# A change to a kernel

A Trainium2 kernel in Tile. Each change is traced through the code before it is run; then its result is given, and at the end why.

## The inputs

From the reference program:

~~~python
D_MODEL = 1024
BATCH = 1
SEQ = 512
DEPTH = 1
N_HEADS_A = 8
HEAD_DIM_A = 64
N_IDX_HEADS = 16
IDX_DIM = 64
TOPK_MAX = 256
N_HEADS_B = 8
QK_NOPE_DIM = 64
QK_ROPE_DIM = 32
V_DIM_B = 64
Q_LORA = 384
KV_LORA = 256
D_MIX = N_HEADS_A * HEAD_DIM_A + N_HEADS_B * V_DIM_B
D_FF = 2816
ROPE_THETA = 10000.0
EPS = 1e-6
Q_BLOCK = 128
PROJ_SIZES = (
    N_HEADS_A * HEAD_DIM_A,
    HEAD_DIM_A,
    HEAD_DIM_A,
    N_IDX_HEADS * IDX_DIM,
    IDX_DIM,
    N_IDX_HEADS,
    Q_LORA,
    KV_LORA,
    QK_ROPE_DIM,
)
D_PROJ = sum(PROJ_SIZES)
kernel_name = "hybrid_dsa_mla_macaron"
_drawn_inputs = setup_inputs
def setup_inputs(seed: int = 0) -> dict:
    key = jax.random.key(seed)
    ks = jax.random.split(key, 20)
    def w(k, shape, fan_in):
        return jax.random.normal(k, shape, jnp.float32) * (fan_in ** -0.5)
    def gain(k, shape):
        return 1.0 + 0.1 * jax.random.normal(k, shape, jnp.float32)
    L = DEPTH
    return {
        "x": jax.random.normal(ks[0], (BATCH, SEQ, D_MODEL), jnp.float32),
        "g_ffn1": gain(ks[1], (L, D_MODEL)),
        "w1_gate": w(ks[2], (L, D_MODEL, D_FF), D_MODEL),
        "w1_up": w(ks[3], (L, D_MODEL, D_FF), D_MODEL),
        "w1_down": w(ks[4], (L, D_FF, D_MODEL), D_FF),
        "g_mix": gain(ks[5], (L, D_MODEL)),
        "w_in": w(ks[6], (L, D_MODEL, D_PROJ), D_MODEL),
        "g_q_lat": gain(ks[7], (L, Q_LORA)),
        "g_kv_lat": gain(ks[8], (L, KV_LORA)),
        "w_uq": w(ks[9], (L, Q_LORA, N_HEADS_B * (QK_NOPE_DIM + QK_ROPE_DIM)), Q_LORA),
        "w_ukv": w(ks[10], (L, KV_LORA, N_HEADS_B * (QK_NOPE_DIM + V_DIM_B)), KV_LORA),
        "w_out": w(ks[11], (L, D_MIX, D_MODEL), D_MIX),
        "g_ffn2": gain(ks[12], (L, D_MODEL)),
        "w2_gate": w(ks[13], (L, D_MODEL, D_FF), D_MODEL),
        "w2_up": w(ks[14], (L, D_MODEL, D_FF), D_MODEL),
        "w2_down": w(ks[15], (L, D_FF, D_MODEL), D_FF),
        "g_final": gain(ks[16], (D_MODEL,)),
    }
def setup_inputs(seed=0):
    import zlib
    import numpy as np
    out = dict(_drawn_inputs(seed))
    spreads = {}
    factors = {'g_q_lat': 5.571, 'g_kv_lat': 3.918, 'g_ffn2': 3.705}
    for name, (base, spread) in spreads.items():
        noise = np.random.default_rng([zlib.crc32(name.encode()), seed]).standard_normal(out[name].shape)
        drawn = base * np.exp(spread * noise) if base else spread * noise
        out[name] = __import__('jax').numpy.asarray(drawn.astype(out[name].dtype))
    for name, factor in factors.items():
        out[name] = (out[name] * factor).astype(out[name].dtype)
    return out
~~~

## The kernel

This version passes the check below. Parts that the changes do not touch are left out, as marked.

~~~python
from contextlib import ExitStack
import concourse.bass as bass
import concourse.tile as tile
from concourse import mybir
from concourse.masks import make_identity
from concourse._compat import with_exitstack
F32 = mybir.dt.float32
F32R = mybir.dt.float32r
AF = mybir.ActivationFunctionType
ALU = mybir.AluOpType
P = 128
T = 512
D = 1024
ND = D // P
FF = 2816
NF = FF // P
NT = T // P
EPS = 1e-6
NEG = -1.0e30
TAKEN = -3.0e38
TOPK = 128
QA0, KA0, VA0, QI0, KI0, WI0, CQ0, CKV0, KR0 = 0, 512, 576, 640, 1664, 1728, 1744, 2128, 2384
class Kernel:
    def __init__(self, ctx, tc):
        self.tc = tc
        self.nc = tc.nc
        pool = lambda name, **k: ctx.enter_context(tc.tile_pool(name=name, bufs=1, **k))
        self.const = pool("const")
        self.resp = pool("resp")
        self.xp = pool("xp")
        self.rawp = pool("rawp")
        self.whp = pool("whp")
        self.psp = pool("psp", space=bass.MemoryType.PSUM)
        self.n = 0
        self.stream = []
        self.loaded = 0
        self.prepared = 0
    def name(self, s):
        self.n += 1
        return f"{s}_{self.n}"
    def ps(self, tag, bufs):
        return self.psp.tile([P, 512], F32, tag=tag, name=self.name(tag), bufs=bufs)
    def acc(self):
        return self.ps("acc", 4)
    def sc(self):
        return self.ps("sc", 2)
    def tr(self):
        return self.ps("tr", 2)
    def xh(self):
        return self.xp.tile([P, T], F32R, tag="xh", name=self.name("xh"), bufs=8)
    def xl(self):
        return self.xp.tile([P, T], F32R, tag="xl", name=self.name("xl"), bufs=8)
    def raw(self):
        return self.rawp.tile([P, 2048], F32, tag="raw", name=self.name("raw"), bufs=2)
    def split(self, hi, lo, src, lo_engine=None):
        self.nc.scalar.activation(hi, src, AF.Copy)
        (lo_engine or self.nc.vector).tensor_tensor(out=lo, in0=src, in1=hi.bitcast(F32), op=ALU.subtract)
    def whl(self):
        t = lambda k: self.whp.tile([P, 1024], F32R, tag="w", name=self.name(k), bufs=6)
        return t("wh"), t("wl")
    def add_weights(self, load, prep):
        self.stream.append([load, prep, None])
        return len(self.stream) - 1
    def weights(self, k, ahead=2, loads_ahead=6):
        n = len(self.stream)
        while self.loaded < min(n, k + loads_ahead + 1):
            if self.stream[self.loaded][0]:
                self.stream[self.loaded][0]()
            self.loaded += 1
        while self.prepared < min(n, k + ahead + 1):
            s = self.stream[self.prepared]
            s[2] = s[1]()
            self.prepared += 1
        return self.stream[k][2]
    def mm3(self, out, wh, wl, xh, xl, first, last):
        mm = self.nc.tensor.matmul
        mm(out, wh, xh, start=first, stop=False)
        mm(out, wh, xl, start=False, stop=False)
        mm(out, wl, xh, start=False, stop=last)
class Norm:
    def __init__(self, k, dim, n, work):
        self.k, self.dim, self.n, self.work = k, dim, n, work
        self.sum, self.i = None, 0
    def add(self, t):
        k, nc = self.k, self.k.nc
        sq = self.work()
        nc.scalar.activation(sq, t, AF.Square)
        self.i += 1
        if self.sum is None:
            self.sum = sq
        elif self.i < self.n:
            nc.gpsimd.tensor_tensor(out=self.sum, in0=self.sum, in1=sq, op=ALU.add)
        else:
            self.last = sq
    def finish(self):
        k, nc = self.k, self.k.nc
        ps = k.tr()
        for t in range(NT):
            for j, s in enumerate((self.sum, self.last)):
                nc.tensor.matmul(ps[:, t:t + 1], s[:, t * P:(t + 1) * P], k.ones, start=(j == 0), stop=(j == 1))
        return rstd_of(k, ps[:, :NT], self.dim)
def rstd_of(k, ms, dim):
    nc = k.nc
    m = k.const.tile([P, NT], F32, tag="ms", name=k.name("ms"), bufs=2)
    nc.scalar.activation(m, ms, AF.Identity, bias=k.eps, scale=1.0 / dim)
    col = k.const.tile([P, NT], F32, tag="rcol", name=k.name("rcol"), bufs=3)
    nc.gpsimd.tensor_tensor(out=col, in0=m, in1=k.mhalf, op=ALU.pow)
    return col
def rows_of(k, col, out):
    nc = k.nc
    pb = k.tr()
    for t in range(NT):
        nc.tensor.matmul(pb[:, t * P:(t + 1) * P], col[:, t:t + 1].to_broadcast([P, P]), k.ident, start=True, stop=True)
    nc.scalar.activation(out, pb, AF.Copy)
    return out
def scaled_split(k, src, g):
    nc = k.nc
    h, l = k.xh(), k.xl()
    nc.scalar.activation(h, src, AF.Copy, scale=g)
    nc.vector.scalar_tensor_tensor(out=l, in0=src, scalar=g, in1=h.bitcast(F32), op0=ALU.mult, op1=ALU.subtract)
    return h, l
def add_ffn_up(k, wg, wu):
    ids = []
# ... lines 124 to 126 left out
        def load(w, key, c=c, cell=cell):
            def f():
                r = k.raw().rearrange("p (d f) -> p d f", d=ND)
                nc.sync.dma_start(r, w[:, c * 256:(c + 1) * 256].rearrange("(d p) f -> p d f", p=P))
                cell[key] = r
            return f
        def prep(key, j, cell=cell):
            def f():
                h, l = k.whl()
                h, l = (x.rearrange("p (d f) -> p d f", d=ND) for x in (h, l))
                k.split(h, l, cell[key][:, :, j * P:(j + 1) * P])
                return h, l
            return f
# ... lines 140 to 143 left out
def ffn_up(k, ids, xs, rows, hT, work):
    nc = k.nc
    out = []
    for ig, iu in ids:
        ps = []
# ... lines 149 to 154 left out
        g = work.tile([P, T], F32, tag="fg", name=k.name("fg"), bufs=2)
        u = work.tile([P, T], F32, tag="fu", name=k.name("fu"), bufs=2)
# ... lines 157 to 164 left out
FGROUPS = [(0, 8), (8, 16), (16, 22)]
def add_down_T(k, w):
    ids = []
# ... lines 168 to 171 left out
            def load(dp=dp, f0=f0, f1=f1, cell=cell):
                r = k.raw()[:, :(f1 - f0) * 256].rearrange("p (f d) -> p f d", f=f1 - f0)
                nc.sync.dma_start(r, w[f0 * P:f1 * P, dp * 256:(dp + 1) * 256].rearrange("(f p) d -> p f d", p=P))
                cell["r"] = r
            def prep(j, f0=f0, f1=f1, cell=cell):
                def f():
                    h, l = k.whl()
                    h, l = (x[:, :(f1 - f0) * P].rearrange("p (f d) -> p f d", f=f1 - f0) for x in (h, l))
                    k.split(h, l, cell["r"][:, :, j * P:(j + 1) * P])
                    return h, l
                return f
            ids.append([k.add_weights(load if j == 0 else None, prep(j)) for j in range(2)])
    return ids
def down_T(k, ids, hs, done):
    it = iter(ids)
    for dp in range(ND // 2):
        ps = [k.acc(), k.acc()]
        for f0, f1 in FGROUPS:
            for j, i in enumerate(next(it)):
                wh, wl = k.weights(i)
                for f in range(f0, f1):
                    k.mm3(ps[j], wh[:, f - f0, :], wl[:, f - f0, :], hs[f][0], hs[f][1], f == 0, f == NF - 1)
        for j in range(2):
            done(2 * dp + j, ps[j])
def add_down(k, w):
    ids = []
    nc = k.nc
    for half in range(2):
        for c0 in range(0, NF, 4):
            c1 = min(NF, c0 + 4)
            cell = {}
            def load(half=half, c0=c0, c1=c1, cell=cell):
                r = k.raw()[:, :(c1 - c0) * 512].rearrange("p (f d) -> p f d", f=c1 - c0)
                nc.sync.dma_start(r, w[c0 * P:c1 * P, half * 512:(half + 1) * 512].rearrange("(f p) d -> p f d", p=P))
                cell["r"] = r
            def prep(f, c0=c0, cell=cell):
                def g():
                    h, l = k.whl()
                    h, l = (x.rearrange("p (f d) -> p f d", f=2) for x in (h, l))
                    k.split(h, l, cell["r"][:, f - c0:f - c0 + 2, :])
                    return h, l
                return g
# ... lines 214 to 218 left out
        ps = [k.acc() for _ in range(NT)]
        mine = [(f, i) for h, f, i in ids if h == half]
# ... lines 221 to 233 left out
def add_mixer_weights(k, w_in, w_uq, w_ukv, w_out):
    nc = k.nc
    ids = {}
    def rows(ap):
        return ap.rearrange("(d p) f -> p d f", p=P)
    def w3(x, a):
        return x.rearrange("p (a b) -> p a b", a=a)
    lo = nc.gpsimd
    cell = {}
    def load_t():
        r = k.raw()[:, :ND * 240].rearrange("p (d f) -> p d f", d=ND)
        nc.sync.dma_start(r[:, :, 0:128], rows(w_in[:, KA0:KA0 + 128]))
        nc.sync.dma_start(r[:, :, 128:208], rows(w_in[:, KI0:KI0 + 80]))
        nc.sync.dma_start(r[:, :, 208:240], rows(w_in[:, KR0:KR0 + 32]))
        cell["t"] = r
    def prep_t(half):
        def f():
            h, l = (w3(x, ND) for x in k.whl())
            o = 32 * half
            for a, b, n in ((0, o, 32), (32, 128 + o, 32), (64, 208 + 16 * half, 16), (80, 192, 16), (96, 64 + o, 32)):
                k.split(h[:, :, a:a + n], l[:, :, a:a + n], cell["t"][:, :, b:b + n])
            return h, l
        return f
    ids["t"] = [k.add_weights(load_t, prep_t(0)), k.add_weights(None, prep_t(1))]
    def rope_chunk(col):
        c = {}
        def load():
            r = k.raw()
            nc.sync.dma_start(w3(r, ND), rows(w_in[:, col:col + 256]))
            c["r"] = r
        def prep(half):
            def f():
                h, l = k.whl()
                src = c["r"].rearrange("p (a b) -> p a b", b=64)[:, :, 32 * half:32 * half + 32]
                k.split(w3(h, 32), w3(l, 32), src, lo)
                return w3(h, ND), w3(l, ND)
            return f
        return [k.add_weights(load, prep(0)), k.add_weights(None, prep(1))]
    ids["qi"] = [rope_chunk(QI0 + 256 * i) for i in range(4)]
    ids["qa"] = [rope_chunk(QA0 + 256 * i) for i in range(2)]
    def plain(col, n):
        c = {}
        def load():
            r = k.raw()[:, :ND * n * P].rearrange("p (d f) -> p d f", d=ND)
            nc.sync.dma_start(r, rows(w_in[:, col:col + n * P]))
            c["r"] = r
        def prep(j):
            def f():
                h, l = (w3(x, ND) for x in k.whl())
                k.split(h, l, c["r"][:, :, j * P:(j + 1) * P], lo)
                return h, l
            return f
        return [k.add_weights(load if j == 0 else None, prep(j)) for j in range(n)]
    ids["lat"] = plain(CQ0, 2) + plain(CQ0 + 256, 2) + plain(CQ0 + 512, 1)
    kv = {}
    def load_kv():
        r = k.raw()
        nc.sync.dma_start(w3(r, 2), rows(w_ukv))
        kv["r"] = r
    def prep_kv(o):
        def f():
            h, l = k.whl()
            src = kv["r"].rearrange("p (a b) -> p a b", b=P)[:, :, o:o + 64]
            k.split(w3(h, 16), w3(l, 16), src, lo)
            return w3(h, 2), w3(l, 2)
        return f
    ids["kv"] = [k.add_weights(load_kv, prep_kv(0)), k.add_weights(None, prep_kv(64))]
    uq = {}
    def load_uq(c):
        def f():
            r = k.raw()[:, :3 * 384]
            nc.sync.dma_start(w3(r, 3), rows(w_uq[:, c * 384:(c + 1) * 384]))
            uq[c] = r.rearrange("p (a h b) -> p a h b", a=3, h=4)
        return f
    def prep_pe():
        h, l = k.whl()
        for half in range(2):
            for c in range(2):
                hv, lv = (x[:, :768].rearrange("p (a s h b) -> p a s h b", a=3, s=2, h=8)[:, :, half, 4 * c:4 * c + 4, :]
                          for x in (h, l))
                k.split(hv, lv, uq[c][:, :, :, 64 + 16 * half:80 + 16 * half], lo)
        return tuple(x[:, :768].rearrange("p (a s b) -> p a s b", a=3, s=2) for x in (h, l))
    def prep_nope(c):
        def f():
            h, l = k.whl()
            hv, lv = (x[:, :768].rearrange("p (a h b) -> p a h b", a=3, h=4) for x in (h, l))
            k.split(hv, lv, uq[c][:, :, :, 0:64], lo)
            return tuple(x[:, :768].rearrange("p (a s b) -> p a s b", a=3, s=2) for x in (h, l))
        return f
    def load_uq_both():
        load_uq(0)()
        load_uq(1)()
    ids["pe"] = k.add_weights(load_uq_both, prep_pe)
    ids["nope"] = [k.add_weights(None, prep_nope(c)) for c in range(2)]
    ids["out"] = []
    for dp in range(ND // 2):
        ids["out"] += plain_rows(k, w_out, dp)
    return ids
def plain_rows(k, w, dp):
    nc = k.nc
    c = {}
    def load():
        r = k.raw().rearrange("p (d f) -> p d f", d=ND)
        nc.sync.dma_start(r, w[:, dp * 256:(dp + 1) * 256].rearrange("(d p) f -> p d f", p=P))
        c["r"] = r
    def prep(j):
        def f():
            h, l = (x.rearrange("p (d f) -> p d f", d=ND) for x in k.whl())
            k.split(h, l, c["r"][:, :, j * P:(j + 1) * P], nc.gpsimd)
            return h, l
        return f
    return [k.add_weights(load if j == 0 else None, prep(j)) for j in range(2)]
def mixer(k, mp, ids, xs, rows1, tabs, g_q, g_kv, row_tile, out_done):
    nc = k.nc
    f32 = lambda: mp.tile([P, T], F32, tag="f", name=k.name("f"), bufs=7)
    f32r = lambda: mp.tile([P, T], F32R, tag="h", name=k.name("h"), bufs=6)
    small = lambda n: mp.tile([P, n], F32, tag=f"s{n}", name=k.name("s"), bufs=6)
    move = nc.sync.dma_start
    def table(src, rows):
        c, s = (mp.tile([P, T], F32, tag="tab", name=k.name("tab"), bufs=2) for _ in range(2))
        nc.sync.dma_start(c, src[0])
        nc.sync.dma_start(s, src[1])
        for t in (c, s):
            nc.gpsimd.tensor_tensor(out=t, in0=t, in1=rows, op=ALU.mult)
        return c, s
    def proj(i, n0=0):
        wh, wl = k.weights(i)
        p = k.acc()[:, n0:]
        for d in range(ND):
            k.mm3(p, wh[:, d, :], wl[:, d, :], xs[d][0][:, n0:], xs[d][1][:, n0:], d == 0, d == ND - 1)
        return p
    def rope(pa, pb, tab, n0=0):
        c, s = (t[:, n0:] for t in tab)
        a1, a2, b1, b2 = (f32()[:, n0:] for _ in range(4))
        nc.vector.tensor_tensor(out=a1, in0=pa, in1=c, op=ALU.mult)
        nc.vector.tensor_tensor(out=b1, in0=pa, in1=s, op=ALU.mult)
        nc.vector.tensor_tensor(out=a2, in0=pb, in1=s, op=ALU.mult)
        nc.vector.tensor_tensor(out=b2, in0=pb, in1=c, op=ALU.mult)
        nc.gpsimd.tensor_tensor(out=a1, in0=a1, in1=a2, op=ALU.subtract)
        nc.gpsimd.tensor_tensor(out=b1, in0=b1, in1=b2, op=ALU.add)
        return a1, b1
    def hl(src, n0=0, eng=None):
        h, l = f32r()[:, n0:], f32r()[:, n0:]
        k.split(h, l, src, eng)
        return h, l
    def mv(dst, src):
        move(dst.bitcast(F32), src.bitcast(F32))
    tk = table(tabs[1], rows1)
    a, b = rope(proj(ids["t"][0]), proj(ids["t"][1]), tk)
    (ah, al), (bh, bl) = hl(a), hl(b)
    kst = lambda nm: mp.tile([P, T], F32R, tag="kst", name=k.name(nm), bufs=4)
    kah, kal, kih, kil = (kst(x) for x in ("kah", "kal", "kih", "kil"))
    for o, hi, lo in ((32, kih, kil), (0, kah, kal)):
        for dst, sa, sb in ((hi, ah, bh), (lo, al, bl)):
            for q in range(4):
                mv(dst[32 * q:32 * q + 32, :], (sa if q % 2 == 0 else sb)[o:o + 32, :])
    kpe = mp.tile([64, T], F32R, tag="kpe", name="kpe", bufs=1)
    for q, s in enumerate((ah, bh, al, bl)):
        mv(kpe[16 * q:16 * q + 16, :], s[64:80, :])
    va = mp.tile([P, NT, P], F32R, tag="va", name="va", bufs=1)
    wt = mp.tile([P, NT, 16], F32, tag="wt", name="wt", bufs=1)
    for half, src in enumerate((a, b)):
# ... lines 396 to 404 left out
    score = {i: mp.tile([P, T], F32, tag="idx", name=f"idx_{i}", bufs=3)[:, :(i + 1) * P] for i in range(1, NT)}
    cm = lambda i: k.cmask[:, 384 - P * i:]
    ta = table(tabs[0], rows1)
    def q_stacks(ab, make, n0=0):
        (ah, al), (bh, bl) = ab
        out = []
        for h in range(4):
            s = make()
            for q, src in enumerate((ah, bh, al, bl)):
                mv(s[32 * q:32 * q + 32, n0:], src[32 * h:32 * h + 32, :])
            out.append(s)
        return out
    def index_heads(c, stacks):
        for j, s in enumerate(stacks):
            h = 4 * c + j
            for i in range(1, NT):
                n = (i + 1) * P
                p = k.sc()[:, :n]
                q = s[:, i * P:(i + 1) * P]
                nc.tensor.matmul(p, q, kih[:, :n], start=True, stop=False)
                nc.tensor.matmul(p, q, kil[:, :n], start=False, stop=True)
                r = f32()[:, :n]
                nc.scalar.activation(r, p, AF.Relu)
                nc.vector.scalar_tensor_tensor(out=score[i], in0=r, scalar=wt[:, i, h:h + 1],
                                               in1=cm(i) if h == 0 else score[i], op0=ALU.mult, op1=ALU.add)
    qst = lambda: mp.tile([P, T], F32R, tag="qst", name=k.name("qst"), bufs=6)
    pending = None
    for c in range(4):
        pa, pb = (proj(i, P) for i in ids["qi"][c])
        a, b = rope(pa, pb, ta, P)
        st = q_stacks((hl(a, P, nc.gpsimd), hl(b, P, nc.gpsimd)), qst, P)
        if pending:
            index_heads(*pending)
        pending = (c, st)
    def topk():
        for i in range(1, NT):
            s = score[i]
            for _ in range(TOPK // 8):
                m8 = small(8)
                nc.vector.max(out=m8, in_=s)
                nc.vector.match_replace(out=s, in_to_replace=m8, in_values=s, imm_value=TAKEN)
                yield
            nc.vector.tensor_scalar(out=s, in0=s, scalar1=TAKEN, scalar2=NEG, op0=ALU.not_equal, op1=ALU.mult)
            yield
    rounds = topk()
    def background(n):
        for _ in range(n):
            next(rounds, None)
    qa = []
    mkqa = lambda: mp.tile([P, T], F32R, tag="qa", name=k.name("qa"), bufs=8)
    for c in range(2):
        pa, pb = (proj(i) for i in ids["qa"][c])
        if pending:
            index_heads(*pending)
            pending = None
        a, b = rope(pa, pb, ta)
        qa += q_stacks((hl(a), hl(b)), mkqa)
        background(4)
    lat = []
    norms = [Norm(k, 384, 3, f32), Norm(k, 256, 2, f32)]
    cols = []
    for j in range(5):
# ... lines 467 to 469 left out
        nm = norms[j >= 3]
        nm.add(x)
        g = g_q[:, j:j + 1] if j < 3 else g_kv[:, j - 3:j - 2]
        h, l = (mp.tile([P, T], F32R, tag="lat", name=k.name("lat"), bufs=10) for _ in range(2))
        nc.scalar.activation(h, x, AF.Copy, scale=g)
# ... lines 475 to 481 left out
    rowsq = rows_of(k, rq, row_tile())
# ... lines 483 to 486 left out
    for pr in range(4):
# ... lines 488 to 491 left out
        if pr == 0:
            pass
    kf = []
    for p in kpairs:
        x = mp.tile([P, T], F32, tag="kf", name=k.name("kf"), bufs=4)
        nc.vector.tensor_tensor(out=x, in0=p, in1=rowskv, op=ALU.mult)
        kf.append(x)
    wv = k.weights(ids["kv"][1])
    vb = []
    for j in range(NT):
        p = k.acc()
# ... lines 503 to 521 left out
    a, b = rope(pab[0], pab[1], tb)
    pe = []
    for src in (a, b):
        h, l = (mp.tile([P, T], F32R, tag="pe", name=k.name("pe"), bufs=4) for _ in range(2))
        k.split(h, l, src)
        pe.append((h, l))
    def finish_half(po, n, dst, odd, tmp):
        top, bot = po[0:64], po[64:128]
        if odd:
            nc.scalar.activation(tmp[64:128], top, AF.Copy)
            nc.vector.tensor_tensor(out=dst[64:128], in0=bot, in1=tmp[64:128], op=ALU.add)
        else:
            nc.scalar.activation(tmp[0:64], bot, AF.Copy)
            nc.vector.tensor_tensor(out=dst[0:64], in0=top, in1=tmp[0:64], op=ALU.add)
    def softmax(p, n, bias, i, st, scale, dst):
        mx, sm = st
        nc.vector.tensor_tensor_reduce(out=dst, in0=p[:, :n], in1=bias, scale=1.0, scalar=-3.0e38, op0=ALU.add, op1=ALU.max,
                                       accum_out=mx)
        nb = small(1)
        nc.vector.tensor_scalar(out=nb, in0=mx, scalar1=-scale, scalar2=None, op0=ALU.mult)
        nc.scalar.activation(dst, dst, AF.Exp, bias=nb, scale=scale, accum_out=sm)
    of = [None] * 8
    def mla_head(h):
        sb = 96.0 ** -0.5
        pr, odd = divmod(h, 2)
        o = 64 * odd
        kh, kl, qh, ql = (k.xh() for _ in range(4))
        khp, klp = kh2[pr]
        qhp, qlp = qh2[pr]
        mv(kh[0:64, :], khp[o:o + 64, :])
        mv(kl[0:64, :], klp[o:o + 64, :])
        mv(kh[64:96, :], kpe[0:32, :])
        mv(kl[64:96, :], kpe[32:64, :])
        mv(qh[0:64, :], qhp[o:o + 64, :])
        mv(ql[0:64, :], qlp[o:o + 64, :])
        for s in range(2):
            mv(qh[64 + 16 * s:80 + 16 * s, :], pe[s][0][16 * h:16 * h + 16, :])
            mv(ql[64 + 16 * s:80 + 16 * s, :], pe[s][1][16 * h:16 * h + 16, :])
        probs = []
        sm = small(4)
        mx = small(4)
        for i in range(NT):
            n = (i + 1) * P
            nn = max(n, 256)
            p = k.sc()
            q0, q1 = qh[:96, i * P:(i + 1) * P], ql[:96, i * P:(i + 1) * P]
            nc.tensor.matmul(p[:, :nn], q0, kh[:96, :nn], start=True, stop=False)
            nc.tensor.matmul(p[:, :nn], q0, kl[:96, :nn], start=False, stop=False)
            nc.tensor.matmul(p[:, :nn], q1, kh[:96, :nn], start=False, stop=True)
            e = f32()[:, :n]
            softmax(p, n, cm(i), i, (mx[:, i:i + 1], sm[:, i:i + 1]), sb, e)
            probs.append(e)
        rc = small(4)
        nc.vector.reciprocal(out=rc, in_=sm)
        for i in range(NT):
            nc.scalar.activation(probs[i], probs[i], AF.Copy, scale=rc[:, i:i + 1])
        po = k.acc()
        for j in range(NT):
            p = k.tr()
            for i in range(j, NT):
                nc.tensor.transpose(p[:, i * P:(i + 1) * P], probs[i][:, j * P:(j + 1) * P], k.ident)
            th, tl = f32r(), f32r()
            if j == 3:
                for t in (th, tl):
                    nc.gpsimd.memset(t[:, 256:384].bitcast(F32), 0.0)
            k.split(th[:, j * P:], tl[:, j * P:], p[:, j * P:])
            c0 = min(j * P, 256)
            v = vb[2 * j + h // 4][:, h % 4, :]
            nc.tensor.matmul(po[:, c0:], v, th[:, c0:], start=(j == 0), stop=False)
            nc.tensor.matmul(po[:, c0:], v, tl[:, c0:], start=False, stop=(j == NT - 1))
        tmp = f32()
        if not odd:
            of[pr] = mp.tile([P, T], F32, tag="kf", name=k.name("of"), bufs=4)
        finish_half(po, T, of[pr], odd, tmp)
        if odd:
            hi, lo = (mp.tile([P, T], F32R, tag="lat", name=k.name("ob"), bufs=10) for _ in range(2))
            k.split(hi, lo, of[pr])
            oT[4 + pr] = (hi, lo)
    oT = [None] * 8
    kh2, qh2 = [None] * 4, [None] * 4
    for pr in range(4):
        wn = k.weights(ids["nope"][pr // 2])
        p = k.acc()
        for a in range(3):
            k.mm3(p, wn[0][:, a, pr % 2, :], wn[1][:, a, pr % 2, :], lat[a][0], lat[a][1], a == 0, a == 2)
        x = f32()
        nc.vector.tensor_tensor(out=x, in0=p, in1=rowsq, op=ALU.mult)
        qh2[pr] = hl(x)
        kh2[pr] = hl(kf[pr])
        for h in (2 * pr, 2 * pr + 1):
            mla_head(h)
            background(4)
    background(60)
    for kt in range(4):
        oT[kt] = (qst(), qst()) if kt < 3 else (kst("oh"), kst("ol"))
    sa = 0.125
    for i in range(NT):
        n = (i + 1) * P
        nn = max(n, 256)
        bias = cm(0) if i == 0 else score[i]
        for g in range(2):
            probs = []
            sm = small(4)
            mx = small(4)
            for h in range(4):
                q = qa[4 * g + h][:, i * P:(i + 1) * P]
                p = k.sc()
                nc.tensor.matmul(p[:, :nn], q, kah[:, :nn], start=True, stop=False)
                nc.tensor.matmul(p[:, :nn], q, kal[:, :nn], start=False, stop=True)
                e = f32()[:, :n]
                softmax(p, n, bias, i, (mx[:, h:h + 1], sm[:, h:h + 1]), sa, e)
                probs.append(e)
            rc = small(4)
            nc.vector.reciprocal(out=rc, in_=sm)
            for h in range(4):
                nc.scalar.activation(probs[h], probs[h], AF.Copy, scale=rc[:, h:h + 1])
            po = k.acc()
            for j in range(i + 1):
                p = k.tr()
                for h in range(4):
                    nc.tensor.transpose(p[:, h * P:(h + 1) * P], probs[h][:, j * P:(j + 1) * P], k.ident)
                th, tl = f32r(), f32r()
                k.split(th, tl, p)
                nc.tensor.matmul(po, va[:, j, :], th, start=(j == 0), stop=False)
                nc.tensor.matmul(po, va[:, j, :], tl, start=False, stop=(j == i))
            tmp = f32()
            o = f32()
            p4 = po.rearrange("p (a b q) -> p a b q", a=2, b=2)
            t4 = tmp.rearrange("p (a b q) -> p a b q", a=2, b=2)
            o4 = o[:, :256].rearrange("p (a q) -> p a q", a=2)
            nc.scalar.activation(t4[0:64, :, 0, :], p4[64:128, :, 0, :], AF.Copy)
# ... lines 653 to 655 left out
            for e in range(2):
                hi, lo = oT[2 * g + e]
                sl = slice(i * P, (i + 1) * P)
                k.split(hi[:, sl], lo[:, sl], o4[:, e, :])
    order = [4, 5, 6, 7, 0, 1, 2, 3]
    for d in range(ND):
        wh, wl = k.weights(ids["out"][d])
        p = k.acc()
        for c, kt in enumerate(order):
# ... lines 665 to 667 left out
def hybrid_layer(ctx: ExitStack, tc: tile.TileContext, a, out):
# ... lines 669 to 673 left out
    mid = add_mixer_weights(k, a["w_in"][0], a["w_uq"][0], a["w_ukv"][0], a["w_out"][0])
# ... lines 675 to 677 left out
    k.ident = const.tile([P, P], F32, name="ident")
    make_identity(nc, k.ident)
    k.ones = const.tile([P, 1], F32, name="ones")
    nc.vector.memset(k.ones, 1.0)
    k.eps = const.tile([P, 1], F32, name="eps")
    nc.vector.memset(k.eps, EPS)
    k.mhalf = const.tile([P, NT], F32, name="mhalf")
    nc.vector.memset(k.mhalf, -0.5)
    ffn = ExitStack()
    fp = ffn.enter_context(tc.tile_pool(name="ffn1", bufs=1))
    hT = lambda: fp.tile([P, T], F32R, tag="hT", name=k.name("hT"), bufs=2 * NF)
    xin = [[None, None] for _ in range(NT)]
    for half in range(2):
        for t in range(NT):
            xt = fp.tile([P, T], F32, tag="hT", name=k.name("x"), bufs=2 * NF)
            nc.sync.dma_start(xt, x[t * P:(t + 1) * P, half * 512:(half + 1) * 512])
            xin[t][half] = xt
    gains = {}
    for nm, n in (("g_ffn1", ND), ("g_mix", ND), ("g_q_lat", 3), ("g_kv_lat", 2), ("g_ffn2", ND)):
        gt = const.tile([P, n], F32, name=nm)
        nc.sync.dma_start(gt, a[nm][0].rearrange("(d p) -> p d", p=P), allow_slow_non_contiguous=True)
        gains[nm] = gt
    k.weights(0)
    res = [k.resp.tile([P, T], F32, name=f"res_{d}") for d in range(ND)]
    xs = []
# ... lines 703 to 708 left out
    ms = const.tile([P, 2, NT], F32, name="ms0")
    for t in range(NT):
        for half in range(2):
            sq = fp.tile([P, T], F32, tag="fg", name=k.name("sq"), bufs=2)
            nc.scalar.activation(sq, xin[t][half], AF.Square, accum_out=ms[:, half, t:t + 1])
    mt = const.tile([P, NT], F32, name="mt0")
    nc.vector.tensor_tensor(out=mt, in0=ms[:, 0, :], in1=ms[:, 1, :], op=ALU.add)
    row_tile = lambda: const.tile([P, T], F32, tag="rows", name=k.name("rows"), bufs=1)
    rows = rows_of(k, rstd_of(k, mt, D), row_tile())
    hs = ffn_up(k, up1, xs, rows, hT, fp)
    xs = []
    norm = Norm(k, D, ND, lambda: fp.tile([P, T], F32, tag="fg", name=k.name("sq"), bufs=2))
    st = {}
    def after_ffn1(d, p):
        nc.vector.scalar_tensor_tensor(out=res[d], in0=p, scalar=0.5, in1=res[d], op0=ALU.mult, op1=ALU.add)
        xs.append(scaled_split(k, res[d], gains["g_mix"][:, d:d + 1]))
        norm.add(res[d])
        if d == ND - 1:
            st["rows"] = rows_of(k, norm.finish(), row_tile())
    down_T(k, dn1, hs, after_ffn1)
    ffn.close()
    mix = ExitStack()
    mp = mix.enter_context(tc.tile_pool(name="mix", bufs=1))
    k.cmask = mp.tile([P, T], F32, name="cmask")
    nc.gpsimd.memset(k.cmask, 0.0)
    nc.gpsimd.affine_select(out=k.cmask, in_=k.cmask, pattern=[[-1, T]], compare_op=ALU.is_ge, fill=NEG, base=384, channel_multiplier=1)
    xs2 = []
    norm2 = Norm(k, D, ND, lambda: mp.tile([P, T], F32, tag="f", name=k.name("sq"), bufs=7))
    def after_mixer(d, p):
        nc.vector.tensor_tensor(out=res[d], in0=p, in1=res[d], op=ALU.add)
        xs2.append(scaled_split(k, res[d], gains["g_ffn2"][:, d:d + 1]))
        norm2.add(res[d])
        if d == ND - 1:
            st["rows2"] = rows_of(k, norm2.finish(), row_tile())
    mixer(k, mp, mid, xs, st["rows"], [(a["tab"][2 * i], a["tab"][2 * i + 1]) for i in range(3)], gains["g_q_lat"], gains["g_kv_lat"],
          row_tile, after_mixer)
    mix.close()
    ffn = ExitStack()
    fp = ffn.enter_context(tc.tile_pool(name="ffn2", bufs=1))
    gfin = fp.tile([P, D], F32, name="gfin")
    nc.sync.dma_start(gfin, a["g_final"].rearrange("(o d) -> o d", o=1).to_broadcast([P, D]))
    hT = lambda: fp.tile([P, T], F32R, tag="hT", name=k.name("hT"), bufs=2 * NF)
# ... lines 751 to 757 left out
    sums = [const.tile([P, 2], F32, name=f"sum_{t}") for t in range(NT)]
    def after_ffn2(half, t, p):
# ... lines 760 to 764 left out
        sq = fp.tile([P, T], F32, tag="fg", name=k.name("sq"), bufs=2)
        nc.scalar.activation(sq, y, AF.Square, accum_out=sums[t][:, half:half + 1])
        if half == 1:
            m = const.tile([P, 1], F32, tag="fm", name=k.name("fm"), bufs=2)
            nc.vector.tensor_tensor(out=m, in0=sums[t][:, 0:1], in1=sums[t][:, 1:2], op=ALU.add)
            m2 = const.tile([P, 1], F32, tag="fm2", name=k.name("fm"), bufs=2)
            nc.vector.tensor_scalar(out=m2, in0=m, scalar1=1.0 / D, scalar2=EPS, op0=ALU.mult, op1=ALU.add)
            r = const.tile([P, 1], F32, tag="fr", name=k.name("fr"), bufs=2)
# ... lines 773 to 779 left out
_INS = ["x", "g_ffn1", "w1_gate", "w1_up", "w1_down", "g_mix", "w_in", "g_q_lat", "g_kv_lat", "w_uq", "w_ukv", "w_out",
        "g_ffn2", "w2_gate", "w2_up", "w2_down", "g_final"]
def _tables():
    import numpy as np
    def freqs(dim):
        return np.float32(10000.0) ** (-np.arange(0, dim, 2, dtype=np.float32) / np.float32(dim))
    pos = np.arange(T, dtype=np.float32)
    fa, fb = freqs(64), freqs(32)
    ang_a = np.tile(fa, 4)[:, None] * pos[None, :]
    ang_k = np.concatenate([fa, fa, fb])[:, None] * pos[None, :]
    ang_b = np.tile(fb, 8)[:, None] * pos[None, :]
# ... lines 791 to 794 left out
def kernel(**inputs):
# ... lines 796 to 804 left out
    for name, v in given.items():
        arrays[f"in_{name}_dram"] = v
        aps[name] = nc.dram_tensor(f"in_{name}_dram", v.shape, _mybir.dt.from_np(v.dtype), kind="ExternalInput").ap()
    out = nc.dram_tensor("out_0_dram", (1, T, D), _mybir.dt.float32, kind="ExternalOutput").ap()
# ... lines 809 to 813 left out
~~~

## The check

Each version is built for the chip and then run in the instruction-level simulator with its race detector on. The run must end, and the outputs must be finite and agree with the reference within bounds. A version can fail by a data race, a semaphore race, a deadlock, NaN or inf, wrong values, a read of memory that it has not written, or a refusal by the build. The simulator fills memory that was never written with NaN and refuses most reads of bytes that still belong to an earlier tile. Tile gives a tile its slot at its first write; tiles of one tag take their slots in the order in which the code first writes them, while other ready work may be reordered; a deadlock over slots is found when the kernel is built.

## Change 1, to the kernel above

~~~diff
--- before.py
+++ after.py
@@ -41,11 +41,8 @@
     def ps(self, tag, bufs):
         return self.psp.tile([P, 512], F32, tag=tag, name=self.name(tag), bufs=bufs)
     def acc(self):
-        return self.ps("acc", 4)
-    def sc(self):
-        return self.ps("sc", 2)
-    def tr(self):
-        return self.ps("tr", 2)
+        return self.ps("ps", 8)
+    sc = tr = acc
     def xh(self):
         return self.xp.tile([P, T], F32R, tag="xh", name=self.name("xh"), bufs=8)
     def xl(self):
@@ -270,7 +267,6 @@
             return f
         return [k.add_weights(load, prep(0)), k.add_weights(None, prep(1))]
     ids["qi"] = [rope_chunk(QI0 + 256 * i) for i in range(4)]
-    ids["qa"] = [rope_chunk(QA0 + 256 * i) for i in range(2)]
     def plain(col, n):
         c = {}
         def load():
@@ -324,6 +320,7 @@
         load_uq(0)()
         load_uq(1)()
     ids["pe"] = k.add_weights(load_uq_both, prep_pe)
+    ids["qa"] = [rope_chunk(QA0 + 256 * i) for i in range(2)]
     ids["nope"] = [k.add_weights(None, prep_nope(c)) for c in range(2)]
     ids["out"] = []
     for dp in range(ND // 2):
@@ -343,14 +340,16 @@
             return h, l
         return f
     return [k.add_weights(load if j == 0 else None, prep(j)) for j in range(2)]
-def mixer(k, mp, ids, xs, rows1, tabs, g_q, g_kv, row_tile, out_done):
-    nc = k.nc
-    f32 = lambda: mp.tile([P, T], F32, tag="f", name=k.name("f"), bufs=7)
-    f32r = lambda: mp.tile([P, T], F32R, tag="h", name=k.name("h"), bufs=6)
+def mixer(k, mp, mix, ids, xs, rows1, tabs, g_q, g_kv, row_tile, out_done):
+    nc = k.nc
+    proj_scope = ExitStack()
+    pp = proj_scope.enter_context(k.tc.tile_pool(name="proj", bufs=1))
+    f32 = lambda: pp.tile([P, T], F32, tag="f", name=k.name("f"), bufs=7)
+    f32r = lambda: pp.tile([P, T], F32R, tag="h", name=k.name("h"), bufs=6)
     small = lambda n: mp.tile([P, n], F32, tag=f"s{n}", name=k.name("s"), bufs=6)
     move = nc.sync.dma_start
     def table(src, rows):
-        c, s = (mp.tile([P, T], F32, tag="tab", name=k.name("tab"), bufs=2) for _ in range(2))
+        c, s = (pp.tile([P, T], F32, tag="tab", name=k.name("tab"), bufs=3) for _ in range(2))
         nc.sync.dma_start(c, src[0])
         nc.sync.dma_start(s, src[1])
         for t in (c, s):
@@ -381,8 +380,8 @@
     tk = table(tabs[1], rows1)
     a, b = rope(proj(ids["t"][0]), proj(ids["t"][1]), tk)
     (ah, al), (bh, bl) = hl(a), hl(b)
-    kst = lambda nm: mp.tile([P, T], F32R, tag="kst", name=k.name(nm), bufs=4)
-    kah, kal, kih, kil = (kst(x) for x in ("kah", "kal", "kih", "kil"))
+    kah, kal = (mp.tile([P, T], F32R, name=nm) for nm in ("kah", "kal"))
+    kih, kil = (pp.tile([P, T], F32R, name=nm) for nm in ("kih", "kil"))
     for o, hi, lo in ((32, kih, kil), (0, kah, kal)):
         for dst, sa, sb in ((hi, ah, bh), (lo, al, bl)):
             for q in range(4):
@@ -427,7 +426,7 @@
                 nc.scalar.activation(r, p, AF.Relu)
                 nc.vector.scalar_tensor_tensor(out=score[i], in0=r, scalar=wt[:, i, h:h + 1],
                                                in1=cm(i) if h == 0 else score[i], op0=ALU.mult, op1=ALU.add)
-    qst = lambda: mp.tile([P, T], F32R, tag="qst", name=k.name("qst"), bufs=6)
+    qst = lambda: pp.tile([P, T], F32R, tag="qst", name=k.name("qst"), bufs=5)
     pending = None
     for c in range(4):
         pa, pb = (proj(i, P) for i in ids["qi"][c])
@@ -450,16 +449,8 @@
     def background(n):
         for _ in range(n):
             next(rounds, None)
-    qa = []
-    mkqa = lambda: mp.tile([P, T], F32R, tag="qa", name=k.name("qa"), bufs=8)
-    for c in range(2):
-        pa, pb = (proj(i) for i in ids["qa"][c])
-        if pending:
-            index_heads(*pending)
-            pending = None
-        a, b = rope(pa, pb, ta)
-        qa += q_stacks((hl(a), hl(b)), mkqa)
-        background(4)
+    if pending:
+        index_heads(*pending)
     lat = []
     norms = [Norm(k, 384, 3, f32), Norm(k, 256, 2, f32)]
     cols = []
@@ -493,7 +484,7 @@
             pass
     kf = []
     for p in kpairs:
-        x = mp.tile([P, T], F32, tag="kf", name=k.name("kf"), bufs=4)
+        x = mp.tile([P, T], F32, tag="kf", name=k.name("kf"), bufs=8)
         nc.vector.tensor_tensor(out=x, in0=p, in1=rowskv, op=ALU.mult)
         kf.append(x)
     wv = k.weights(ids["kv"][1])
@@ -522,130 +513,141 @@
     a, b = rope(pab[0], pab[1], tb)
     pe = []
     for src in (a, b):
-        h, l = (mp.tile([P, T], F32R, tag="pe", name=k.name("pe"), bufs=4) for _ in range(2))
+        h, l = (mp.tile([P, T], F32R, tag="kf", name=k.name("pe"), bufs=8) for _ in range(2))
         k.split(h, l, src)
         pe.append((h, l))
-    def finish_half(po, n, dst, odd, tmp):
-        top, bot = po[0:64], po[64:128]
-        if odd:
-            nc.scalar.activation(tmp[64:128], top, AF.Copy)
-            nc.vector.tensor_tensor(out=dst[64:128], in0=bot, in1=tmp[64:128], op=ALU.add)
-        else:
-            nc.scalar.activation(tmp[0:64], bot, AF.Copy)
-            nc.vector.tensor_tensor(out=dst[0:64], in0=top, in1=tmp[0:64], op=ALU.add)
-    def softmax(p, n, bias, i, st, scale, dst):
-        mx, sm = st
-        nc.vector.tensor_tensor_reduce(out=dst, in0=p[:, :n], in1=bias, scale=1.0, scalar=-3.0e38, op0=ALU.add, op1=ALU.max,
-                                       accum_out=mx)
-        nb = small(1)
+    qa = []
+    mkqa = lambda: mp.tile([P, T], F32R, tag="qa", name=k.name("qa"), bufs=8)
+    for c in range(2):
+        pa, pb = (proj(i) for i in ids["qa"][c])
+        a, b = rope(pa, pb, ta)
+        qa += q_stacks((hl(a), hl(b)), mkqa)
+        background(4)
+    oT = [None] * 8
+    proj_scope.close()
+    ap = mix.enter_context(k.tc.tile_pool(name="attn", bufs=1))
+    f32 = lambda: ap.tile([P, T], F32, tag="f", name=k.name("f"), bufs=3)
+    f32r = lambda: ap.tile([P, T], F32R, tag="h", name=k.name("h"), bufs=8)
+    k.work = f32
+    def prob(n):
+        return (ap.tile([P, 256], F32, tag="p1", name=k.name("p"), bufs=6) if n <= 256 else
+                ap.tile([P, T], F32, tag="p2", name=k.name("p"), bufs=8))[:, :n]
+    def softmax(scores, scale):
+        mx, sm, nb, rc = (small(4) for _ in range(4))
+        out = []
+        for c, (p, bias) in enumerate(scores):
+            n = bias.shape[1]
+            e = prob(n)
+            nc.vector.tensor_tensor_reduce(out=e, in0=p[:, :n], in1=bias, scale=1.0, scalar=-3.0e38, op0=ALU.add, op1=ALU.max,
+                                           accum_out=mx[:, c:c + 1])
+            out.append(e)
         nc.vector.tensor_scalar(out=nb, in0=mx, scalar1=-scale, scalar2=None, op0=ALU.mult)
-        nc.scalar.activation(dst, dst, AF.Exp, bias=nb, scale=scale, accum_out=sm)
-    of = [None] * 8
-    def mla_head(h):
-        sb = 96.0 ** -0.5
-        pr, odd = divmod(h, 2)
-        o = 64 * odd
-        kh, kl, qh, ql = (k.xh() for _ in range(4))
-        khp, klp = kh2[pr]
-        qhp, qlp = qh2[pr]
-        mv(kh[0:64, :], khp[o:o + 64, :])
-        mv(kl[0:64, :], klp[o:o + 64, :])
-        mv(kh[64:96, :], kpe[0:32, :])
-        mv(kl[64:96, :], kpe[32:64, :])
-        mv(qh[0:64, :], qhp[o:o + 64, :])
-        mv(ql[0:64, :], qlp[o:o + 64, :])
-        for s in range(2):
-            mv(qh[64 + 16 * s:80 + 16 * s, :], pe[s][0][16 * h:16 * h + 16, :])
-            mv(ql[64 + 16 * s:80 + 16 * s, :], pe[s][1][16 * h:16 * h + 16, :])
-        probs = []
-        sm = small(4)
-        mx = small(4)
-        for i in range(NT):
+        for c, e in enumerate(out):
+            nc.scalar.activation(e, e, AF.Exp, bias=nb[:, c:c + 1], scale=scale, accum_out=sm[:, c:c + 1])
+        nc.vector.reciprocal(out=rc, in_=sm)
+        for c, e in enumerate(out):
+            nc.vector.tensor_scalar(out=e, in0=e, scalar1=rc[:, c:c + 1], scalar2=None, op0=ALU.mult)
+        return out
+    class Mla:
+        scale = 96.0 ** -0.5
+        of = None
+        def __init__(self, h):
+            self.h = h
+        def gather(self):
+            h = self.h
+            pr, odd = divmod(h, 2)
+            if not odd:
+                wn = k.weights(ids["nope"][pr // 2])
+                p = k.acc()
+                for a in range(3):
+                    k.mm3(p, wn[0][:, a, pr % 2, :], wn[1][:, a, pr % 2, :], lat[a][0], lat[a][1], a == 0, a == 2)
+                x = f32()
+                nc.vector.tensor_tensor(out=x, in0=p, in1=rowsq, op=ALU.mult)
+                Mla.q = [f32r(), f32r()]
+                k.split(*Mla.q, x)
+                Mla.k = [f32r(), f32r()]
+                k.split(*Mla.k, kf[pr])
+            o = 64 * odd
+            self.st = kh, kl, qh, ql = [k.xh() for _ in range(4)]
+            for dst, src in zip(self.st, Mla.k + Mla.q):
+                mv(dst[0:64, :], src[o:o + 64, :])
+            mv(kh[64:96, :], kpe[0:32, :])
+            mv(kl[64:96, :], kpe[32:64, :])
+            for s in range(2):
+                for e, dst in enumerate((qh, ql)):
+                    mv(dst[64 + 16 * s:80 + 16 * s, :], pe[s][e][16 * h:16 * h + 16, :])
+        def score(self):
+            kh, kl, qh, ql = self.st
+            out = []
+            for i in range(NT):
+                nn = max((i + 1) * P, 256)
+                p = k.sc()
+                q0, q1 = (q[:96, i * P:(i + 1) * P] for q in (qh, ql))
+                nc.tensor.matmul(p[:, :nn], q0, kh[:96, :nn], start=True, stop=False)
+                nc.tensor.matmul(p[:, :nn], q0, kl[:96, :nn], start=False, stop=False)
+                nc.tensor.matmul(p[:, :nn], q1, kh[:96, :nn], start=False, stop=True)
+                out.append((p, cm(i)))
+            self.probs = softmax(out, self.scale)
+        def apply(self):
+            h, probs = self.h, self.probs
+            pr, odd = divmod(h, 2)
+            po = k.acc()
+            for j in range(NT):
+                p = k.tr()
+                for i in range(j, NT):
+                    nc.tensor.transpose(p[:, i * P:(i + 1) * P], probs[i][:, j * P:(j + 1) * P], k.ident)
+                th, tl = f32r(), f32r()
+                if j == 3:
+                    for t in (th, tl):
+                        nc.gpsimd.memset(t[:, 256:384].bitcast(F32), 0.0)
+                k.split(th[:, j * P:], tl[:, j * P:], p[:, j * P:])
+                c0 = min(j * P, 256)
+                v = vb[2 * j + h // 4][:, h % 4, :]
+                nc.tensor.matmul(po[:, c0:], v, th[:, c0:], start=(j == 0), stop=False)
+                nc.tensor.matmul(po[:, c0:], v, tl[:, c0:], start=False, stop=(j == NT - 1))
+            tmp = f32()
+            if not odd:
+                Mla.of = mp.tile([P, T], F32, tag="kf", name=k.name("of"), bufs=8)
+            of = Mla.of
+            top, bot = slice(0, 64), slice(64, 128)
+            mine, other = (bot, top) if odd else (top, bot)
+            nc.scalar.activation(tmp[mine], po[other], AF.Copy)
+            nc.vector.tensor_tensor(out=of[mine], in0=po[mine], in1=tmp[mine], op=ALU.add)
+            if odd:
+                oT[4 + pr] = tuple(mp.tile([P, T], F32R, tag="lat", name=k.name("ob"), bufs=10) for _ in range(2))
+                k.split(*oT[4 + pr], of)
+    class Dsa:
+        scale = 0.125
+        def __init__(self, i, g):
+            self.i, self.g = i, g
+        def gather(self):
+            if self.i == 0:
+                for kt in (2 * self.g, 2 * self.g + 1):
+                    oT[kt] = tuple(mp.tile([P, T], F32R, tag="kf", name=k.name("oa"), bufs=8) for _ in range(2))
+        def score(self):
+            i = self.i
             n = (i + 1) * P
             nn = max(n, 256)
-            p = k.sc()
-            q0, q1 = qh[:96, i * P:(i + 1) * P], ql[:96, i * P:(i + 1) * P]
-            nc.tensor.matmul(p[:, :nn], q0, kh[:96, :nn], start=True, stop=False)
-            nc.tensor.matmul(p[:, :nn], q0, kl[:96, :nn], start=False, stop=False)
-            nc.tensor.matmul(p[:, :nn], q1, kh[:96, :nn], start=False, stop=True)
-            e = f32()[:, :n]
-            softmax(p, n, cm(i), i, (mx[:, i:i + 1], sm[:, i:i + 1]), sb, e)
-            probs.append(e)
-        rc = small(4)
-        nc.vector.reciprocal(out=rc, in_=sm)
-        for i in range(NT):
-            nc.scalar.activation(probs[i], probs[i], AF.Copy, scale=rc[:, i:i + 1])
-        po = k.acc()
-        for j in range(NT):
-            p = k.tr()
-            for i in range(j, NT):
-                nc.tensor.transpose(p[:, i * P:(i + 1) * P], probs[i][:, j * P:(j + 1) * P], k.ident)
-            th, tl = f32r(), f32r()
-            if j == 3:
-                for t in (th, tl):
-                    nc.gpsimd.memset(t[:, 256:384].bitcast(F32), 0.0)
-            k.split(th[:, j * P:], tl[:, j * P:], p[:, j * P:])
-            c0 = min(j * P, 256)
-            v = vb[2 * j + h // 4][:, h % 4, :]
-            nc.tensor.matmul(po[:, c0:], v, th[:, c0:], start=(j == 0), stop=False)
-            nc.tensor.matmul(po[:, c0:], v, tl[:, c0:], start=False, stop=(j == NT - 1))
-        tmp = f32()
-        if not odd:
-            of[pr] = mp.tile([P, T], F32, tag="kf", name=k.name("of"), bufs=4)
-        finish_half(po, T, of[pr], odd, tmp)
-        if odd:
-            hi, lo = (mp.tile([P, T], F32R, tag="lat", name=k.name("ob"), bufs=10) for _ in range(2))
-            k.split(hi, lo, of[pr])
-            oT[4 + pr] = (hi, lo)
-    oT = [None] * 8
-    kh2, qh2 = [None] * 4, [None] * 4
-    for pr in range(4):
-        wn = k.weights(ids["nope"][pr // 2])
-        p = k.acc()
-        for a in range(3):
-            k.mm3(p, wn[0][:, a, pr % 2, :], wn[1][:, a, pr % 2, :], lat[a][0], lat[a][1], a == 0, a == 2)
-        x = f32()
-        nc.vector.tensor_tensor(out=x, in0=p, in1=rowsq, op=ALU.mult)
-        qh2[pr] = hl(x)
-        kh2[pr] = hl(kf[pr])
-        for h in (2 * pr, 2 * pr + 1):
-            mla_head(h)
-            background(4)
-    background(60)
-    for kt in range(4):
-        oT[kt] = (qst(), qst()) if kt < 3 else (kst("oh"), kst("ol"))
-    sa = 0.125
-    for i in range(NT):
-        n = (i + 1) * P
-        nn = max(n, 256)
-        bias = cm(0) if i == 0 else score[i]
-        for g in range(2):
-            probs = []
-            sm = small(4)
-            mx = small(4)
+            out = []
             for h in range(4):
-                q = qa[4 * g + h][:, i * P:(i + 1) * P]
+                q = qa[4 * self.g + h][:, i * P:(i + 1) * P]
                 p = k.sc()
                 nc.tensor.matmul(p[:, :nn], q, kah[:, :nn], start=True, stop=False)
                 nc.tensor.matmul(p[:, :nn], q, kal[:, :nn], start=False, stop=True)
-                e = f32()[:, :n]
-                softmax(p, n, bias, i, (mx[:, h:h + 1], sm[:, h:h + 1]), sa, e)
-                probs.append(e)
-            rc = small(4)
-            nc.vector.reciprocal(out=rc, in_=sm)
-            for h in range(4):
-                nc.scalar.activation(probs[h], probs[h], AF.Copy, scale=rc[:, h:h + 1])
+                out.append((p, cm(0) if i == 0 else score[i]))
+            self.probs = softmax(out, self.scale)
+        def apply(self):
+            i, g = self.i, self.g
             po = k.acc()
             for j in range(i + 1):
                 p = k.tr()
                 for h in range(4):
-                    nc.tensor.transpose(p[:, h * P:(h + 1) * P], probs[h][:, j * P:(j + 1) * P], k.ident)
+                    nc.tensor.transpose(p[:, h * P:(h + 1) * P], self.probs[h][:, j * P:(j + 1) * P], k.ident)
                 th, tl = f32r(), f32r()
                 k.split(th, tl, p)
                 nc.tensor.matmul(po, va[:, j, :], th, start=(j == 0), stop=False)
                 nc.tensor.matmul(po, va[:, j, :], tl, start=False, stop=(j == i))
-            tmp = f32()
-            o = f32()
+            tmp, o = f32(), f32()
             p4 = po.rearrange("p (a b q) -> p a b q", a=2, b=2)
             t4 = tmp.rearrange("p (a b q) -> p a b q", a=2, b=2)
             o4 = o[:, :256].rearrange("p (a q) -> p a q", a=2)
@@ -657,6 +659,17 @@
                 hi, lo = oT[2 * g + e]
                 sl = slice(i * P, (i + 1) * P)
                 k.split(hi[:, sl], lo[:, sl], o4[:, e, :])
+    units = [Mla(h) for h in range(8)] + [Dsa(i, g) for i in range(NT) for g in range(2)]
+    for u in range(-2, len(units)):
+        if 0 <= u + 2 < len(units):
+            units[u + 2].gather()
+        if 0 <= u + 1 < len(units):
+            if u + 1 == 10:
+                background(60)
+            units[u + 1].score()
+        if u >= 0:
+            units[u].apply()
+        background(4)
     order = [4, 5, 6, 7, 0, 1, 2, 3]
     for d in range(ND):
         wh, wl = k.weights(ids["out"][d])
@@ -733,14 +746,14 @@
     nc.gpsimd.memset(k.cmask, 0.0)
     nc.gpsimd.affine_select(out=k.cmask, in_=k.cmask, pattern=[[-1, T]], compare_op=ALU.is_ge, fill=NEG, base=384, channel_multiplier=1)
     xs2 = []
-    norm2 = Norm(k, D, ND, lambda: mp.tile([P, T], F32, tag="f", name=k.name("sq"), bufs=7))
+    norm2 = Norm(k, D, ND, lambda: k.work())
     def after_mixer(d, p):
         nc.vector.tensor_tensor(out=res[d], in0=p, in1=res[d], op=ALU.add)
         xs2.append(scaled_split(k, res[d], gains["g_ffn2"][:, d:d + 1]))
         norm2.add(res[d])
         if d == ND - 1:
             st["rows2"] = rows_of(k, norm2.finish(), row_tile())
-    mixer(k, mp, mid, xs, st["rows"], [(a["tab"][2 * i], a["tab"][2 * i + 1]) for i in range(3)], gains["g_q_lat"], gains["g_kv_lat"],
+    mixer(k, mp, mix, mid, xs, st["rows"], [(a["tab"][2 * i], a["tab"][2 * i + 1]) for i in range(3)], gains["g_q_lat"], gains["g_kv_lat"],
           row_tile, after_mixer)
     mix.close()
     ffn = ExitStack()
~~~

### Trace

1. The hunks in order.
 - `acc`, `sc`, `tr`: three PSUM tags (4, 2, 2) become one tag `ps` with 8 slots.
 - `ids["qa"]` moves in the weight stream from after `qi` to after `pe`, before `nope`.
 - `mixer` takes `mix`; a pool `proj` holds `f` (7), `h` (6) and `tab` (2 becomes 3).
 - `kah`, `kal` go to `mp` as single tiles; `kih`, `kil` go to `proj`; `qst` goes to `proj` with 5 slots.
 - The `qa` projection loop moves from before the latents to after the `pe` splits, still using `ta`.
 - `kf` goes from 4 to 8 slots and also holds `pe`, `of` and `oa`.
 - `proj` closes; a pool `attn` opens with `f` (3), `h` (8), `p1` (6), `p2` (8).
 - Attention becomes classes `Mla` and `Dsa`, run as gather, score and apply over `units`, three stages deep.
 - `norm2` takes its work tile from `k.work`; the `mixer` call passes `mix`.

2. PSUM. Before: 4 + 2 + 2 = 8 tiles of [128, 512] fp32, one 2 KiB bank each. After: 8 tiles of the same size, again 8 banks. In the unit loop, `score` writes at most 4 banks and `softmax` reads them out at once; `apply` holds one `po` and successive `p`. `down_T` holds two. Could a holder wait on a later tile of the tag? Every printed reader of a score bank is a `tensor_tensor_reduce` needing only a `p1` or `p2` slot, so no PSUM cycle shows.

3. Weight stream after the move. The order is `t`(2), `qi`(8), `lat`(5), `kv`(2), `pe`(1), `qa`(4), `nope`(2), `out`(8). Indices: `t` 0-1, `qi` 2-9, `lat` 10-14, `kv` 15-16, `pe` 17, `qa` 18-21, `nope` 22-23, `out` 24-31. The code uses `pe`, then `qa` in the moved loop, then `nope` in `Mla.gather`, so use order matches stream order and `s[2]` is filled before it is returned.

4. Raw tiles under that order. `raw` is `tag="raw", ... bufs=2`. `load_uq_both` calls `load_uq(0)()` and `load_uq(1)()`, each with its own `k.raw()`: two tiles, uq0 and uq1, filling both slots. Their readers are `prep_pe` (both, columns from 64), `prep_nope(0)` (`uq[0][:, :, :, 0:64]`) and `prep_nope(1)` (uq1).
 The next raw tile in code order was the first `out` chunk, after all of these readers had their place. Now it is the first `qa` chunk: `r = k.raw()`, then a DMA into it. Call it rqa0. Which slot can it take? The earlier raw tile, `kv`, gave way to uq0 or uq1; both slots now hold uq tiles. rqa0 needs uq0 or uq1 released, and a release depends on all accessors, so at the earliest after `prep_nope(0)` or `prep_nope(1)` has read.

5. Can `prep_nope(0)` run before rqa0 is loaded? `prep_nope(0)` calls `k.whl()`, two tiles of tag `w`, 6 slots. `weights` prepares strictly in index order: `while self.prepared < min(n, k + ahead + 1)`. By hand, with `ahead=2`: `weights(17)` has prepared up to 19, thus `qa` 18 and 19; `weights(18)` reaches 20; `weights(19)` reaches 21; `weights(20)` reaches 22, which is `nope` 0. So the `w` tiles of 18 to 21 are written in code ahead of those of 22.
 The preparation of 18 is `k.split(w3(h, 32), w3(l, 32), src, lo)` with `src` from `c["r"]`, that is rqa0. Its first write reads rqa0 and waits for that DMA. Tiles of one tag are first written in code order, so the `w` tiles of 22 cannot take slots before those of 18 have.

6. The cycle, closed link by link: DMA into rqa0 waits for a release of uq0 or uq1; that waits for the split in `prep_nope(0)` or `prep_nope(1)`; that split's first write of its `w` tiles comes after the `w` tiles of 18; the split of 18 waits for the DMA into rqa0. A different reordering of other ready work does not help, since both tag orders are fixed. In the old order `nope` came directly after `pe`, and no raw tile lay between the uq loads and their last readers. The finding is a slot deadlock on every schedule.

7. `tab` with 3 slots. `tk` takes two; `ta` takes two more, live now until the moved `rope(pa, pb, ta)`. `rope(pab[0], pab[1], tb)` runs before that. The line making `tb` is left out; if it is a `table` call, two tiles would be needed while `ta` holds two of three slots. That would be a second cycle, but it hangs on an unseen line and is not counted.

8. SBUF space. Old tags: `f` 14, `h` 12, `tab` 4, `kst` 8, `qst` 12, `qa` 16, `kf` 8, `lat` 20, `pe` 8: 102 KiB per partition. New in `mp`: `kf` 16, `lat` 20, `qa` 16, `kah`+`kal` 4: 56. `proj`: `f` 14, `h` 12, `tab` 6, `kih`+`kil` 4, `qst` 10: 46. `attn`: `f` 6, `h` 16, `p1` 6, `p2` 16: 44, after `proj` closes. The peak is 56 + 46 = 102 KiB, and dropping the `s1` tag gives a little back. Growth is absent.

9. Names and operands. `rope` and `hl` look up `f32` and `f32r` when called; their last call is before the rebinding, so they use `proj`. `Mla.q` and `Mla.k` are set by the even head's `gather` and read by it and the odd head's; the next even `gather` comes later. `k.work` is set before `after_mixer` can run, and `norm2` holds one sum plus two squares in 3 slots. `gather` takes 4 `xh` of 8, so two heads fit. GpSimd gains no PSUM operand: the `lo` splits read SBUF, and the memsets write `th`, `tl` in SBUF.

10. `score` before the masks. `background(60)` runs at `u + 1 == 10`, just before `Dsa(1, 0).score()`, the first to read `score[i]`. There are 3 x 17 = 51 rounds, so the biases are finished by then. Units 8 and 9 use `cm(0)`.

11. Weighing. Steps 8 to 10 found nothing that fails. Step 6 is certain from printed lines: two raw slots held by uq tiles whose last readers stand behind `qa` preparations that need a raw slot. Step 7 is only possible. A deadlock over slots is found at the build, ahead of any numerical result. The expected outcome is a deadlock reported when the kernel is built.

Verdict before the run: it deadlocks (chance of passing: 4 in 100).

### Result

The version deadlocked.

~~~text
DeadlockException: Deadlock detected!
Tile tab_674_3752 (needed by I-3754, InstDMACopy from kernel.py::354) is waiting for a slot of tag 'tab' of pool 'proj' (bufs=3); all of that tag's slots are held by tab_410_2682, tab_411_2683, tab_673_3751.
Tile xh_741_4047 (needed by I-4055, InstDMACopy from kernel.py::379) is waiting for a slot of tag 'xh' of pool 'xp' (bufs=8); all of that tag's slots are held by xh_311_1950, xh_314_1957, xh_334_2129, xh_337_2137, xh_357_2309, xh_360_2317, xh_380_2507, xh_383_2515.
Tile raw_607_3467 (needed by I-3468, InstDMACopy from kernel.py::259) is waiting for a slot of tag 'raw' of pool 'rawp' (bufs=2); all of that tag's slots are held by raw_595_3416, raw_596_3418.
Tile xl_662_3706 (needed by I-3707, InstActivation from kernel.py::501) is waiting for a slot of tag 'xl' of pool 'xp' (bufs=8); all of that tag's slots are held by xl_312_1951, xl_315_1958, xl_335_2130, xl_338_2138, xl_358_2310, xl_361_2318, xl_381_2508, xl_384_2516.
If the tiles on a line above must be live at the same time, raise bufs= for their tag or give some of them another tag.
  line 822, in kernel: with _tile.TileContext(nc) as tc:
~~~

## Trying a fix

Step 6 found the `raw` line: `raw_607` waits while `raw_595` and `raw_596`, the uq pair, fill both slots. Step 7 suspected `tab`: `tab_674` finds three slots held by `tab_410`, `tab_411` (`ta`) and `tab_673`. No step found the other two lines. The sixteen tiles holding `xh` and `xl` are likely `xs`, which the moved `qa` projections still read. `xh_741` is asked for by `mv` in `Mla.gather`; `xl_662` is asked for from left-out code, likely the eight `vb` tiles. The moved stream entry and the moved loop set all four off. A larger `bufs` for `tab` would leave three waits. A repair has to end every use of `xs` and `ta` before these claims and keep `nope` next to `pe`. Returning the `qa` stream entry and projections to before the latents supplies both; the pools, merged PSUM tag and unit pipeline stay.

~~~diff
--- before.py
+++ after.py
@@ -268,4 +268,5 @@
         return [k.add_weights(load, prep(0)), k.add_weights(None, prep(1))]
     ids["qi"] = [rope_chunk(QI0 + 256 * i) for i in range(4)]
+    ids["qa"] = [rope_chunk(QA0 + 256 * i) for i in range(2)]
     def plain(col, n):
         c = {}
@@ -321,5 +322,4 @@
         load_uq(1)()
     ids["pe"] = k.add_weights(load_uq_both, prep_pe)
-    ids["qa"] = [rope_chunk(QA0 + 256 * i) for i in range(2)]
     ids["nope"] = [k.add_weights(None, prep_nope(c)) for c in range(2)]
     ids["out"] = []
@@ -452,4 +452,11 @@
     if pending:
         index_heads(*pending)
+    qa = []
+    mkqa = lambda: mp.tile([P, T], F32R, tag="qa", name=k.name("qa"), bufs=8)
+    for c in range(2):
+        pa, pb = (proj(i) for i in ids["qa"][c])
+        a, b = rope(pa, pb, ta)
+        qa += q_stacks((hl(a), hl(b)), mkqa)
+        background(4)
     lat = []
     norms = [Norm(k, 384, 3, f32), Norm(k, 256, 2, f32)]
@@ -517,11 +524,4 @@
         k.split(h, l, src)
         pe.append((h, l))
-    qa = []
-    mkqa = lambda: mp.tile([P, T], F32R, tag="qa", name=k.name("qa"), bufs=8)
-    for c in range(2):
-        pa, pb = (proj(i) for i in ids["qa"][c])
-        a, b = rope(pa, pb, ta)
-        qa += q_stacks((hl(a), hl(b)), mkqa)
-        background(4)
     oT = [None] * 8
     proj_scope.close()
~~~

With `qa` at 10 to 13, `nope` at 22 and 23 follows `pe` at 21, so both uq tiles can be read out. `ta` ends before the likely `tb`, so three `tab` slots suffice, and the latents become the last readers of `xs`. Tags and sizes are unchanged: the 102 KiB peak of step 8 stands. The remaining risk is a fault in the new attention pipeline that the build stop hid, such as the six `p1` slots, where two `Dsa` units ask for eight; `apply` can still free the first four. Chance of passing: 83 in 100.

The patched version passed the check.

The run confirms that the patched version ends with right values; it was not run on a chip. It cures the deadlock and keeps the pools, the merged PSUM tag and the unit pipeline, but gives up the late place of the `qa` projections. That `xl_662` is a `vb` tile and that the latents read `xs` last rest on left-out lines. No run tested the stream entry or the loop alone. The sentence above on what a repair has to do is too strict: it describes one way, and the message itself names more slots or another tag as others, where space allows.

## Why change 1 failed

The rule: a slot frees only after the last access to its tile, and, as the check says, tiles of one tag are first written in code order. A wait is fatal when the last access of every tile that holds a slot of the tag stands behind the waiting work.

Before the change the next raw tile after the uq pair was an `out` chunk. The `w` tiles of `nope` came before those of `out`, so `prep_nope` waited on no later raw tile. `ta` was last read before the latents, ahead of `tb`.

On a chip. The build stops while the instructions are being ordered, so no program exists and nothing reaches a chip.

The trace in hindsight. The forecast of a deadlock was right. Step 6 decided it, on the weight order of step 5, and its chain holds. Two remarks about the old order are wrong: step 4 puts the first `out` raw tile after the uq readers, and step 6 says that no raw tile lay between the uq loads and their last readers. With `loads_ahead=6`, the old `weights(18)` already asked for that `out` chunk, before `weights(20)` and `weights(21)` prepared `nope`. What made that order safe was the order of the `w` tiles. Step 2 also leaves out the `small(4)` slot that `accum_out` needs, which changes nothing here. Recounted: 51 rounds, 102 KiB before and at the new peak, mixer stream indices 0 to 31, counted from `t`.

Step 7 rested on the left-out line that makes `tb` and rightly left it uncounted; the tab line settles that doubt. The patched version keeps three slots and passes, because `ta` is finished before `tb`. The trace did not follow `xs`, likely still held in `xh` and `xl` until the late `qa` projections, so the message's other two lines were not foreseen.

To carry over. When a projection is moved later, list every tile it still reads (raw weights, tables, activations), and check, for each tag, that no tile waits for the slot of an earlier tile whose last reader can run only after the waiting tile is written. The moved work can stand on either side: it can need the slot, as the `qa` raw tile does, or be the last reader, as the late `rope` is for `ta`.
